# A change to a kernel

A Trainium2 kernel in Tile. Each change is traced through the code before it is run; then its result is given, and at the end why.

## The inputs

From the reference program:

~~~python
D_MODEL = 1024
BATCH = 1
SEQ = 128
DEPTH = 1
DEC_BATCH = 1
DEC_SEQ = 512
PAST_LEN = 256
GRID_W = 64
ML_HEADS = 4
ML_HEAD_DIM = D_MODEL // ML_HEADS
ML_WIDTH = ML_HEADS * ML_HEAD_DIM
DA_HEADS = 8
DA_HEAD_DIM = D_MODEL // (2 * DA_HEADS)
DA_V_DIM = 2 * DA_HEAD_DIM
DA_QK_WIDTH = 2 * DA_HEADS * DA_HEAD_DIM
DA_WIDTH = DA_HEADS * DA_V_DIM
D_FF = 2816
N_MOD = 9
N_GATE_COLS = 4 * ML_HEADS
CHUNK = 128
Q_BLOCK = 128
ROPE_BASE = 10000.0
EPS = 1e-6
IN_SIZES = (ML_WIDTH, ML_WIDTH, ML_WIDTH, ML_WIDTH, N_GATE_COLS,
            DA_QK_WIDTH, DA_QK_WIDTH, DA_WIDTH, D_MODEL, D_MODEL)
D_IN = 4 * ML_WIDTH + N_GATE_COLS + 2 * DA_QK_WIDTH + DA_WIDTH + 2 * D_MODEL
kernel_name = 'diffusion_hybrid_mlstm_diffattn_step'
~~~

The reference program's inputs, by name, type and shape:

~~~text
x_prompt: float32 [1, 128, 1024]
x_sample: float32 [1, 512, 1024]
c: float32 [1, 1024]
cache_k: float32 [1, 1, 256, 8, 2, 64]
cache_v: float32 [1, 1, 256, 8, 128]
state_C: float32 [1, 1, 2, 4, 256, 256]
state_n: float32 [1, 1, 2, 4, 256]
state_m: float32 [1, 1, 2, 4]
c_ctx: float32 [1024]
w_ada: float32 [1, 1024, 9216]
b_ada: float32 [1, 9216]
g_norm: float32 [1, 3, 1024]
ffn1_w1: float32 [1, 1024, 2816]
ffn1_w3: float32 [1, 1024, 2816]
ffn1_w2: float32 [1, 2816, 1024]
ffn2_w1: float32 [1, 1024, 2816]
ffn2_w3: float32 [1, 1024, 2816]
ffn2_w2: float32 [1, 2816, 1024]
w_in: float32 [1, 1024, 9232]
b_gate: float32 [1, 16]
g_qn: float32 [1, 64]
g_kn: float32 [1, 64]
lam_q1: float32 [1, 64]
lam_k1: float32 [1, 64]
lam_q2: float32 [1, 64]
lam_k2: float32 [1, 64]
g_sub: float32 [1, 128]
g_mh: float32 [1, 4, 256]
w_br_m: float32 [1, 1024, 1024]
w_br_d: float32 [1, 1024, 1024]
w_out: float32 [1, 1024, 1024]
~~~

## The kernel

This version passes the check below. Parts that the changes do not touch are left out, as marked.

~~~python
from contextlib import ExitStack
import concourse.bass as bass
import concourse.tile as tile
from concourse import mybir
from concourse._compat import with_exitstack
F32 = mybir.dt.float32
F32R = mybir.dt.float32r
AF = mybir.ActivationFunctionType
ALU = mybir.AluOpType
AX = mybir.AxisListType
PSUM = bass.MemoryType.PSUM
DRAM = bass.MemoryType.DRAM
D = 1024
F = 2816
NS = 512
NP = 128
T = NS + NP
HALF = T // 2
KT = D // 128
FB = F // 256
EPS = 1e-6
LAM_INIT = 0.8 - 0.6
SEGS = (((0, HALF, 0),), ((HALF, NS, 0), (NS, T, 1)))
NEG = -1.0e30
@with_exitstack
def tile_trunk(ctx: ExitStack, tc: tile.TileContext, a: dict):
    nc = tc.nc
    act = nc.scalar.activation
    vec = nc.vector
    pool_e = nc.gpsimd
    def tt(eng, out, in0, in1, op):
        eng.tensor_tensor(out=out, in0=in0, in1=in1, op=op)
    def stt(out, in0, scalar, in1, op0, op1):
        vec.scalar_tensor_tensor(out=out, in0=in0, scalar=scalar, in1=in1, op0=op0, op1=op1)
    def ts(out, in0, s1, op0, s2=None, op1=None):
        if s2 is None:
            vec.tensor_scalar(out=out, in0=in0, scalar1=s1, scalar2=None, op0=op0)
# ... lines 38 to 44 stand in the diff
    hp = ctx.enter_context(tc.tile_pool(name="hh", bufs=1))
    dp = ctx.enter_context(tc.tile_pool(name="scratch", bufs=1, space=DRAM))
    def load(pool, shape, src, **kw):
        t = pool.tile(shape, F32, **kw)
        nc.sync.dma_start(out=t, in_=src)
        return t
    cT = load(cp, [128, KT, 2], a["cT"], name="cT")
    sel = load(cp, [128, 2], a["sel"], name="sel")
    b_ada = load(cp, [128, 72], a["b_ada"], name="b_ada")
    g_norm = load(cp, [128, 3, KT], a["g_norm"], name="g_norm")
    ones = cp.tile([128, 128], F32, name="ones")
    vec.memset(ones, 1.0)
    ident = cp.tile([128, 128], F32, name="ident")
    identr = cp.tile([128, 128], F32R, name="identr")
    mod = cp.tile([128, 72, 2], F32, name="mod")
    scale = cp.tile([128, 3, KT, 2], F32, name="scale")
    half_m = cp.tile([128, 2, KT, 2], F32, name="half_m")
    def m_of(j):
        return mod[:, j * KT : (j + 1) * KT, :]
# ... lines 64 to 69 stand in the diff
        raw = load_raw(src)
        act(h, raw, AF.Copy)
        tt(l_eng or pool_e, lo, raw, h.bitcast(F32), ALU.subtract)
        return h, lo
    def split_w(src, pool=None, tag="w", l_eng=None):
        p = pool or wp
        h = p.tile([128, 2048], F32R, tag=tag + "H", name="wH")
        lo = p.tile([128, 2048], F32R, tag=tag + "L", name="wL")
        return split_into(h, lo, src, l_eng)
    def mm3(ps, lh, ll, rh, rl, first, last):
        nc.tensor.matmul(ps, lh, rh, start=first, stop=False)
        nc.tensor.matmul(ps, lh, rl, start=False, stop=False)
        nc.tensor.matmul(ps, ll, rh, start=False, stop=last)
    def newton_rsqrt(y, v, tmp):
# ... lines 84 to 112 stand in the diff
        for s0, s1, j in SEGS[hf]:
            t = tmp.tile([128, HALF], F32, tag="nt", name="nt", bufs=2)
            tv = t[:, : s1 - s0]
# ... lines 116 to 187 stand in the diff
                    p = psum.tile([128, 512], F32, tag="mm", name="ps_y")
                    p = p[:, :HALF]
                    for f in range(2):
# ... lines 191 to 198 stand in the diff
        fp = ph.enter_context(tc.tile_pool(name="ffn1", bufs=1))
        psum = ph.enter_context(tc.tile_pool(name="ps1", bufs=8, space=PSUM))
        x_all = xp.tile([128, KT, T], F32, name="x")
        for hf in range(2):
            nc.sync.dma_start(out=x_all[:, :, half(hf)], in_=a["x"][:, :, half(hf)])
        x = [x_all[:, d, :] for d in range(KT)]
        cpad = fp.tile([128, KT, 32], F32, name="cpad")
# ... lines 206 to 212 stand in the diff
                fp.tile([128, 2048], F32R, tag="w3H", name="w3H", bufs=2),
                fp.tile([128, 2048], F32R, tag="w3L", name="w3L", bufs=2),
# ... lines 215 to 222 stand in the diff
            t = ada_tags[k]
            raw = load(fp, [128, 2048], a["w_ada_k"][k], tag=t, name="raw_a", bufs=2 if t[:2] == "w3" else 1)
            ps = psum.tile([128, 512], F32, tag="mm", name="ps_a")
            for kk in range(KT):
                q = 32 * (kk % 4)
                nc.tensor.matmul(
# ... lines 229 to 235 stand in the diff
                nc.tensor.matmul(ps2[:, 2 * i : 2 * i + 2], mrow[:, i * 128 : (i + 1) * 128], sel, start=True, stop=True)
                ts(mod[:, ct, :], ps2[:, 2 * i : 2 * i + 2], b_ada[:, ct : ct + 1], ALU.add)
            scale_of(0, 1, k, k + 1)
            for hf in range(2):
                norm_apply(x, 0, 0, hf, k, rs[hf], *hh, fp)
        csil = fp.tile([128, 2, D], F32, name="csil")
        junk = fp.tile([128, D], F32, name="junk")
        def mod_tile(gi):
            raw = load_raw(a["w_ada_c"][gi])
            for i in range(2):
                ct = 16 + 2 * gi + i
                for v in range(2):
                    vec.tensor_tensor_reduce(
                        out=junk, in0=raw[:, i * D : (i + 1) * D], in1=csil[:, v, :], op0=ALU.mult, op1=ALU.add,
# ... lines 250 to 256 stand in the diff
                vec.tensor_copy(identr, ident)
                act(csil, csil, AF.Silu)
# ... lines 259 to 279 stand in the diff
        p = psum.tile([128, 512], F32, tag="mm", name="ps_t")
        p = p[:, :256]
        tok = slice(i * 128, (i + 1) * 128)
        for k in range(KT):
            mm3(p, hH[:, k, tok], hL[:, k, tok], wh[:, k * 256 : (k + 1) * 256], wl[:, k * 256 : (k + 1) * 256], k == 0, k == KT - 1)
        evac(p, i)
    def feat_unit(psum, w, mt, hf, evac, z=None):
        wh, wl = w
        zH, zL = z or (hH, hL)
        cs = half(hf)
        p = psum.tile([128, 512], F32, tag="mm", name="ps_p")
        p = p[:, :HALF]
        for k in range(KT):
            col = k * 256 + mt * 128
            mm3(p, wh[:, col : col + 128], wl[:, col : col + 128], zH[:, k, cs], zL[:, k, cs], k == 0, k == KT - 1)
        evac(p, mt, hf)
# ... lines 296 to 303 stand in the diff
        def one(self):
            g = self.q[0]
            self.prefetch(0)
            self.prefetch(1)
            cost, f = g[1].pop(0)
            f(g[2])
            if not g[1]:
# ... lines 311 to 326 stand in the diff
    def tok_units(psum, evac):
        return [(2.6, lambda w, i=i: tok_unit(psum, w, i, evac)) for i in range(5)]
    def feat_units(psum, evac, z=None):
        return [
            (3.3, lambda w, mt=mt, hf=hf: feat_unit(psum, w, mt, hf, evac, z)) for mt in range(2) for hf in range(2)
        ]
    aT_dram = dp.tile([128, KT, T], F32, name="aT_dram")
    zT_dram = dp.tile([128, KT, T], F32, name="zT_dram")
    v_dram = dp.tile([4, 128, 5, 256], F32, name="v_dram")
    o_dram = dp.tile([128, KT, T], F32, name="o_dram")
    gm_dram = dp.tile([128, KT, T], F32, name="gm_dram")
    gd_dram = dp.tile([128, KT, T], F32, name="gd_dram")
    nm_dram = dp.tile([64, T], F32, name="nm_dram")
# ... lines 340 to 346 left out
    psum = att.enter_context(tc.tile_pool(name="ps2", bufs=5, space=PSUM))
    ps_s = att.enter_context(tc.tile_pool(name="ps2s", bufs=1, space=PSUM))
    fill = Fill()
    def gate_rows(gt):
        raw = load(gt, [128, KT, 128], a["w_g"], name="wg_raw")
        wgH = gt.tile([128, KT, 128], F32R, name="wgH")
        wgL = gt.tile([128, KT, 128], F32R, name="wgL")
        act(wgH, raw, AF.Copy)
        tt(pool_e, wgL, raw, wgH.bitcast(F32), ALU.subtract)
        b_g = load(gt, [128, 1], a["b_gate"], name="b_g")
        m0 = load(gt, [64, 1], a["state_m"], name="m0")
        def row(name):
            return gt.tile([64, T], F32, name=name)
        fg, ig = row("fg"), row("ig")
        for hf in range(2):
            cs = half(hf)
            p = psum.tile([128, 512], F32, tag="mm", name="ps_g")
            p = p[:, :HALF]
            for k in range(KT):
                mm3(p, wgH[:, k, :], wgL[:, k, :], hH[:, k, cs], hL[:, k, cs], k == 0, k == KT - 1)
            act(fg[:, cs], p[0:64], AF.Identity, bias=b_g[0:64])
            act(ig[:, cs], p[64:128], AF.Identity, bias=b_g[64:128])
# ... lines 369 to 371 left out
        act(e, e, AF.Ln, bias=1.0)
        stt(lf, fg, 0.0, e, ALU.min, ALU.subtract)
# ... lines 374 to 377 left out
        vec.tensor_tensor_scan(out=b[0:4], data0=keep[0:4], data1=lf[0:4], initial=0.0, op0=ALU.mult, op1=ALU.add)
        vec.tensor_tensor_scan(out=b[32:36, ::-1], data0=keep[32:36, ::-1], data1=lf[32:36, ::-1], initial=0.0, op0=ALU.mult, op1=ALU.add)
        tt(vec, u, ig, b, ALU.subtract)
# ... lines 381 to 385 left out
        for d0, fl in ((0, False), (32, True)):
            r = slice(d0, d0 + 4)
            for c0, c1, init in ((0, 512, m0[r, 0:1]), (512, 640, 0.0)):
                def v(t):
                    w = t[r, c0:c1]
                    return w[:, ::-1] if fl else w
                vec.tensor_tensor_scan(out=v(M), data0=v(A), data1=v(u), initial=init, op0=ALU.add, op1=ALU.max)
# ... lines 393 to 396 left out
        tt(vec, mn, Ml, bl, ALU.add)
# ... lines 398 to 404 left out
        tt(vec, dc, MP, Ml, ALU.subtract)
# ... lines 406 to 409 left out
        ts(nM, M, -1.0, ALU.mult)
        nc.sync.dma_start(out=nm_dram, in_=nM)
        QA = gt.tile([128, T], F32, name="QA")
        QB = gt.tile([128, T], F32, name="QB")
# ... lines 414 to 416 left out
        tt(vec, r3(e), r3(u), Ml[:, :, None].to_broadcast([64, 5, 128]), ALU.subtract)
        act(QA[64:128], e, AF.Exp)
        tt(vec, r3(ig), r3(nM), MP[:, :, None].to_broadcast([64, 5, 128]), ALU.add)
        act(QB[0:64], ig, AF.Exp)
        tt(vec, b, nM, b, ALU.subtract)
# ... lines 422 to 424 left out
    def gate_cols(QA, QB):
        for i in range(5):
            p = psum.tile([128, 512], F32, tag="mm", name="ps_c")
            for j, Q in enumerate((QA, QB)):
# ... lines 429 to 460 left out
    def qk_norm_rope(raw, tab):
        A, B, g = tab
        sq = ap.tile([128, 5, 256], F32, tag="pk", name="sq", bufs=2)
        act(sq, raw, AF.Square)
        ss = ap.tile([128, 20], F32, tag="ss", name="ss", bufs=2)
        vec.tensor_reduce(out=ss, in_=sq.rearrange("p t (g d) -> p (t g) d", d=64), axis=AX.X, op=ALU.add)
        rs = rstd_of(ap, ss, 1.0 / 64, [128, 20], "qk")
# ... lines 468 to 483 left out
    def project_q(pr):
        q_tok[pr] = t = ap.tile([128, 5, 256], F32, tag="qtok", name="q_tok")
        def evac(p, i):
            act(t[:, i, :], p, AF.Copy)
            if i == 4:
                qk_norm_rope(t, tabs[0])
        return a["w_dq"][pr], tok_units(psum, evac)
    def project_k(pr):
        k_tok[pr] = t = ap.tile([128, 5, 256], F32, tag="ktok", name="k_tok")
        def evac(p, i):
            act(t[:, i, :], p, AF.Copy)
            if i == 4:
                qk_norm_rope(t, tabs[1])
                nc.sync.dma_start(out=a["new_k"][:, pr * 256 : (pr + 1) * 256], in_=t[:, 4, :])
        return a["w_dk"][pr], tok_units(psum, evac)
    def project_v(pr):
        v_tok[pr] = t = ap.tile([128, 7, 256], F32, tag="vtok", name="v_tok")
        nc.sync.dma_start(out=t[:, 4:6, :], in_=a["cache_v"][:, :, pr * 256 : (pr + 1) * 256])
        def evac(p, i):
            act(t[:, i if i < 4 else 6, :], p, AF.Copy)
            if i == 4:
                nc.sync.dma_start(out=a["new_v"][:, pr * 256 : (pr + 1) * 256], in_=t[:, 6, :])
        return a["w_dv"][pr], tok_units(psum, evac)
    class Head:
        def __init__(self, hd):
            self.hd = hd
            self.pr, self.h = divmod(hd, 2)
            self.s = {}
        def pack(self):
            hs = slice(self.h * 128, (self.h + 1) * 128)
            qv = q_tok[self.pr][:, :, hs].rearrange("p t (c d) -> p t c d", c=2)
            kv = k_tok[self.pr][:, :, hs].rearrange("p t (c d) -> p t c d", c=2)
            qpk = ap.tile([128, 5, 4, 64], F32R, tag="pk", name="qpk", bufs=2)
            act(qpk[:, :, 0::3, :], qv, AF.Copy)
            tt(vec, qpk[:, :, 1:3, :], qv, qpk[:, :, 0::3, :].bitcast(F32), ALU.subtract)
            self.qT = ap.tile([128, 2, T], F32R, tag="qT", name="qT")
            self.kH = ap.tile([128, 2, 896], F32R, tag="kH", name="kH")
            self.kL = ap.tile([128, 2, 896], F32R, tag="kL", name="kL")
            def transposes(pk, dst, cols_of, ev):
                for i0, n in ((0, 2), (2, 2), (4, 1)):
                    p = psum.tile([128, 2, 2, 128], F32R, tag="mm", name="ps_qkT")
# ... lines 525 to 529 left out
            def ev_a(o, i):
                act(o, i, AF.Copy)
# ... lines 532 to 536 left out
            for i in range(2):
                act(kpk[:, :, i::2, :], kv, AF.Copy)
            for i in range(2):
                tt(vec, kp2[:, :, i::2, :], kv, kpk[:, :, i::2, :].bitcast(F32), ALU.subtract)
            def kt(pk, dst, ev):
                for i0, n in ((0, 2), (2, 2), (4, 1)):
                    p = psum.tile([128, 2, 2, 128], F32R, tag="mm", name="ps_qkT")
# ... lines 544 to 551 left out
            act(self.kH[:, :, 512:768], ck, AF.Copy)
            tt(pool_e, self.kL[:, :, 512:768], ck, self.kH[:, :, 512:768].bitcast(F32), ALU.subtract)
            self.ao = ap.tile([128, 5, 128], F32, tag="ao", name="ao")
        def scores(self, qi):
            s = ps_s.tile([128, 1536], F32, tag="sc", name="sc")
            qs = slice(qi * 128, (qi + 1) * 128)
# ... lines 558 to 576 left out
            ts(nm, mx, -0.125, ALU.mult)
            p0 = ap.tile([128, 768], F32, tag="p0", name="p0", bufs=2)
            p1 = ap.tile([128, 768], F32, tag="p1", name="p1")
            for c, p in enumerate((p0, p1)):
                act(p[:, :w], sv[:, c, :], AF.Exp, bias=nm[:, c : c + 1], scale=0.125, accum_out=sm[:, c : c + 1])
            vec.reciprocal(rc, sm)
            stt(r, sm[:, 0:1], nlam, rc[:, 1:2], ALU.mult, ALU.mult)
            stt(p0[:, :w], p1[:, :w], r, p0[:, :w], ALU.mult, ALU.add)
            self.s[qi] = (p0, rc)
        def turn(self, qi):
# ... lines 587 to 589 left out
            for k0 in range(0, nk, 4):
                n = min(4, nk - k0)
                p = psum.tile([128, 4, 128], F32, tag="mm", name="ps_wT")
                for k in range(n):
                    nc.tensor.transpose(p[:, k, :], p0[:, (k0 + k) * 128 : (k0 + k + 1) * 128], ident)
                if k0 == 0:
                    act(wT[:, :n, :], p[:, :n, :], AF.Copy)
# ... lines 597 to 599 left out
        def values(self, qi):
            wT, rc = self.s.pop(qi)
            nk = 6 if qi < 4 else 1
            p = psum.tile([128, 512], F32, tag="mm", name="ps_o")
            p = p[:, :128]
            for k in range(nk):
                kk = k if qi < 4 else 6
                nc.tensor.matmul(p, wT[:, k, :], v_tok[self.pr][:, kk, self.h * 128 : (self.h + 1) * 128], start=k == 0, stop=k == nk - 1)
            ts(self.ao[:, qi, :], p, rc[:, 0:1], ALU.mult)
        def finish_norm(self):
            ao = self.ao
            sq = ap.tile([128, 5, 128], F32, tag="asq", name="asq")
            act(sq, ao, AF.Square)
            ss = ap.tile([128, 5], F32, tag="ass", name="ass")
            vec.tensor_reduce(out=ss, in_=sq, axis=AX.X, op=ALU.add)
            rs = rstd_of(ap, ss, 1.0 / 128, [128, 5], "ao")
            tt(vec, ao, ao, rs[:, :, None].to_broadcast([128, 5, 128]), ALU.mult)
        def finish(self):
            aT = ap.tile([128, T], F32, tag="asq", name="aT")
            for i0, n in ((0, 4), (4, 1)):
                p = psum.tile([128, 4, 128], F32, tag="mm", name="ps_aT")
                for i in range(n):
# ... lines 622 to 636 stand in the diff
    mqT, mkT = pairs("q", "mqT"), pairs("k", "mkT")
    def q_evac(h):
        return lambda p, mt, hf: act(mqT[h][:, mt, half(hf)], p, AF.Copy, scale=0.0625)
    def k_evac(h):
        return lambda p, mt, hf: vec.tensor_copy(mkT[h][:, mt, half(hf)], p)
    def v_evac(h):
        def f(p, i):
            t = ap.tile([128, HALF], F32, tag="stage", name="stage", bufs=2)
            act(t[:, 0:256], p, AF.Copy)
            nc.sync.dma_start(out=v_dram[h][:, i, :], in_=t[:, 0:256])
        return f
    def o_evac(h):
        def f(p, mt, hf):
            t = ap.tile([128, HALF], F32, tag="stage", name="stage", bufs=2)
            act(t, p, AF.Exp, scale=-1.0)
# ... lines 652 to 657 stand in the diff
        if qi == 0:
            pr, hh_ = divmod(h, 2)
            if hh_ == 0:
# ... lines 661 to 671 stand in the diff
        if n > 0:
            hp_, qp = seq[n - 1]
            P = heads[hp_]
            P.turn(qp)
            fill.run(3.0)
            P.values(qp)
            if qp == 4:
                P.finish_norm()
                if hp_ % 2 == 1:
                    fill.run_through(project_v(hp_ // 2 + 1))
                else:
                    fill.run(3.0)
                P.finish()
        fill.run(4.0 if qi < 4 else 1.0)
    P = heads[7]
    P.turn(4)
    fill.run(3.0)
    P.values(4)
    P.finish_norm()
    fill.drain()
# ... lines 692 to 694 left out
    mp = ml.enter_context(tc.tile_pool(name="ml", bufs=1))
    psum = ml.enter_context(tc.tile_pool(name="ps3", bufs=8, space=PSUM))
    mask = load(mp, [128, 2, 128], a["mask"], name="mask")
    def gate_evac(dst, g):
        def f(p, mt, hf):
            t = mp.tile([128, HALF], F32, tag="stage", name="stage", bufs=3)
            act(t, p, AF.Copy)
            nc.sync.dma_start(out=dst[:, 2 * g + mt, half(hf)], in_=t)
        return f
    for g in range(4):
        fill.granule(a["w_gm"][g], feat_units(psum, gate_evac(gm_dram, g)))
        fill.granule(a["w_gd"][g], feat_units(psum, gate_evac(gd_dram, g)))
    class Memory:
        def __init__(self, h):
            self.h = h
        def load(self):
# ... lines 711 to 716 left out
            for d in range(2):
# ... lines 718 to 720 left out
                tt(pool_e, self.P[:, :, d, :], self.P[:, :, d, :], mask[:, d, None, :].to_broadcast([128, 5, 128]), ALU.add)
# ... lines 722 to 725 left out
        def prep(self, i):
            h = self.h
            q, k = mqT[h], mkT[h]
            tok = slice(i * 128, (i + 1) * 128)
            p = psum.tile([128, 512], F32, tag="mm", name="ps_k")
            for dt in range(2):
                nc.tensor.transpose(p[:, dt * 128 : (dt + 1) * 128], k[:, dt, tok], ident)
            act(self.ktok[:, i, :], p[:, 0:256], AF.Copy)
            p = psum.tile([128, 512], F32, tag="mm", name="ps_st")
# ... lines 735 to 737 left out
            for d in range(2):
                act(self.P[:, i, d, :], self.P[:, i, d, :], AF.Exp, bias=cols[:, i, 0, 4 * d + h : 4 * d + h + 1])
            tt(vec, self.P[:, i], p[:, None, :].to_broadcast([128, 2, 128]), self.P[:, i], ALU.mult)
        def cell(self, i, d, accumulate, inter, update):
# ... lines 742 to 744 left out
            p1 = psum.tile([128, 512], F32, tag="mm", name="ps_n1")
            p1 = p1[:, :258]
            nc.tensor.matmul(p1, self.P[:, i, d, :], va[:, i, :], start=True, stop=True)
            tok = slice(i * 128, (i + 1) * 128)
            num = p1
            if inter:
                p2 = psum.tile([128, 512], F32, tag="mm", name="ps_n2")
# ... lines 752 to 755 left out
                act(num, p2, AF.Copy, scale=cols[:, i, 2, hd : hd + 1])
                tt(vec, num, p1, num, ALU.add)
            if update:
                wv_ = mp.tile([128, 258], F32, tag="wv", name="wv", bufs=2)
                act(wv_, va[:, i, :], AF.Copy, scale=cols[:, i, 1, hd : hd + 1])
# ... lines 761 to 764 left out
                for dt in range(2):
                    p3 = psum.tile([128, 512], F32, tag="mm", name="ps_u")
                    p3 = p3[:, :258]
                    nc.tensor.matmul(p3, self.ktok[:, i, dt * 128 : (dt + 1) * 128], wv_, start=True, stop=True)
                    if inter:
                        stt(new[:, dt, :], C[:, dt, :], decay[:, 32 * d + h, i : i + 1], p3, ALU.mult, ALU.add)
                    else:
                        act(new[:, dt, :], p3, AF.Copy)
# ... lines 773 to 784 left out
        def stats(self):
# ... lines 786 to 790 left out
            ss = mp.tile([128, 5], F32, tag="hss", name="hss")
# ... lines 792 to 795 left out
        def finish(self, i):
            hs, so = self.hs, self.so
            stt(hs[:, i, :], hs[:, i, :], self.rs[:, i : i + 1], self.g, ALU.mult, ALU.mult)
            p = psum.tile([128, 512], F32, tag="mm", name="ps_hT")
            for dt in range(2):
                nc.tensor.transpose(p[:, dt * 128 : (dt + 1) * 128], hs[:, i, dt * 128 : (dt + 1) * 128], ident)
            tok = slice(i * 128, (i + 1) * 128)
            tt(vec, so[:, :, tok], p[:, 0:256].rearrange("p (a b) -> p a b", a=2), so[:, :, tok], ALU.mult)
# ... lines 804 to 808 left out
    for i in range(5):
        mem[0].prep(i)
        fill.run(1.0)
    for h in range(4):
# ... lines 813 to 821 left out
        for j, st in enumerate(steps):
            if st[0] == 4 and st[1] == 0 and h < 3:
                mem[h + 1].load_c()
            m.cell(*st)
            if later:
                later.pop(0)()
            fill.run(2.0)
        for f in later:
            f()
        m.stats()
    fill.drain()
    y1 = pairs("q", "y1")
    x_pairs = pairs("k", "x")
    x = [x_pairs[d // 2][:, d % 2, :] for d in range(KT)]
    def operand(pool, src, tiles):
        zH, zL = tiles
        for d in range(KT):
            t = pool.tile([128, T], F32, tag="zst", name="zst", bufs=3)
            nc.sync.dma_start(out=t, in_=src[:, d, :])
            act(zH[:, d, :], t, AF.Copy)
            tt(vec if d % 2 else pool_e, zL[:, d, :], t, zH[:, d, :].bitcast(F32), ALU.subtract)
    def gate_of(pool, src, g, mt, hf):
        t = pool.tile([128, HALF], F32, tag="stage", name="sig", bufs=3)
        nc.sync.dma_start(out=t, in_=src[:, 2 * g + mt, half(hf)])
        act(t, t, AF.Sigmoid)
        return t
    def d_evac(pool, g):
        def f(p, mt, hf):
            t = gate_of(pool, gd_dram, g, mt, hf)
            tt(vec, y1[g][:, mt, half(hf)], p, t, ALU.mult)
        return f
    aHL = hh_tiles(hp)
    operand(mp, aT_dram, aHL)
    fill.granule(a["w_brd"][0], feat_units(psum, d_evac(mp, 0), aHL))
    for i in range(5):
        fill.run(3.0)
        mem[3].finish(i)
    fill.drain()
    ml.close()
    mix.close()
    psum = ctx.enter_context(tc.tile_pool(name="ps4", bufs=8, space=PSUM))
    zp = ctx.enter_context(tc.tile_pool(name="zz", bufs=1))
    with tc.tile_pool(name="gate", bufs=1) as gp:
        for g in range(1, 4):
            fill.granule(a["w_brd"][g], feat_units(psum, d_evac(gp, g), aHL))
        fill.run(13.0)
        zHL = hh_tiles(zp)
        operand(gp, zT_dram, zHL)
        fill.run(30.0)
        yH, yL = hh_tiles(hp)
        def m_evac(g):
            def f(p, mt, hf):
                cs = half(hf)
                t = gate_of(gp, gm_dram, g, mt, hf)
                tt(vec, t, p, t, ALU.mult)
                tt(vec, t, t, y1[g][:, mt, cs], ALU.add)
                d = 2 * g + mt
                act(yH[:, d, cs], t, AF.Copy)
                tt(pool_e, yL[:, d, cs], t, yH[:, d, cs].bitcast(F32), ALU.subtract)
            return f
        for g in range(4):
            fill.granule(a["w_brm"][g], feat_units(psum, m_evac(g), zHL))
        for g in range(4):
            nc.sync.dma_start(out=x_pairs[g], in_=x_dram[:, 2 * g : 2 * g + 2, :])
        fill.drain()
    with tc.tile_pool(name="ffn2", bufs=1) as fp:
        class Halves:
            def __init__(self, lo, hi):
                self.t = (lo, hi)
# ... lines 891 to 894 left out
        W = [split_w(a["w_out"][g]) for g in range(2)]
        W.append(split_w(a["w_out"][2], fp, "w2"))
        raw = load_raw(a["w_out"][3])
        t = [qk_pool.tile([128, 1024], F32R, tag=f"q{i}", name="wo") for i in range(4)]
        for i in range(2):
            r = raw[:, i * 1024 : (i + 1) * 1024]
            act(t[i], r, AF.Copy)
            tt(pool_e, t[2 + i], r, t[i].bitcast(F32), ALU.subtract)
        W.append((Halves(t[0], t[1]), Halves(t[2], t[3])))
# ... lines 904 to 915 stand in the diff
        def g_tiles2():
            return (
# ... lines 918 to 927 stand in the diff
}
def lay_out(inputs):
    import numpy as np
    i = {k: np.asarray(v) for k, v in inputs.items()}
    f32 = np.float32
    o = {}
    def cols(w):
        return w.reshape(8, 128, w.shape[1] // 256, 256).transpose(2, 1, 0, 3)
    def rows(w):
        return w.reshape(w.shape[0] // 256, 2, 128, 1024).transpose(0, 2, 1, 3)
    x = np.concatenate([i["x_sample"][0], i["x_prompt"][0]], 0)
    o["x"] = x.T.reshape(8, 128, 640).transpose(1, 0, 2)
# ... lines 940 to 948 left out
    o["b_ada"] = i["b_ada"][0].reshape(72, 128).T
# ... lines 950 to 952 left out
    o["w_ada_c"] = wa[:, 2048:].T.reshape(28, 2, 128, 1024).transpose(0, 2, 1, 3)
    for s, n in (("a", "ffn1"), ("b", "ffn2")):
        o["w1" + s] = cols(i[n + "_w1"][0])
        o["w3" + s] = cols(i[n + "_w3"][0])
        o["w2" + s] = rows(i[n + "_w2"][0])
    w = i["w_in"][0]
    at = 0
    for n, width in (("mq", 1024), ("mk", 1024), ("mv", 1024), ("mo", 1024), ("g", 16), ("dq", 1024), ("dk", 1024), ("dv", 1024), ("gm", 1024), ("gd", 1024)):
        s = w[:, at : at + width]
        at += width
        if n != "g":
            o["w_" + n] = cols(s)
            continue
# ... lines 966 to 1007 left out
    s, t = np.arange(128)[:, None], np.arange(128)[None, :]
    mask[:, 0][s > t] = NEG
    mask[:, 1][s < t] = NEG
    o["mask"] = mask
    return {k: np.ascontiguousarray(v) for k, v in o.items()}
def build(nc, shapes):
    a = {}
    for n, s in shapes.items():
# ... lines 1016 to 1022 stand in the diff
    c = r["new_c"].transpose(0, 1, 3, 2, 4).reshape(1, 1, 2, 4, 256, 258)
    return (
        y[512:].reshape(1, 128, 1024).copy(), y[:512].reshape(1, 512, 1024).copy(),
        r["new_k"].reshape(1, 1, 128, 8, 2, 64), r["new_v"].reshape(1, 1, 128, 8, 128),
        c[..., :256].copy(), c[..., 256].copy(), r["new_m"].reshape(1, 1, 2, 4),
    )
def kernel(**inputs):
    import concourse.bacc as _bacc
# ... lines 1031 to 1033 left out
    build(nc, {k: v.shape for k, v in o.items()})
    r = _run(nc, [{"in_" + k: v for k, v in o.items()}], core_ids=[0])
    return unpack({n: r.results[0]["out_" + n] for n in _OUTS})
~~~

## The check

Each version is built for the chip and then run in the instruction-level simulator with its race detector on. The run must end, and the outputs must be finite and agree with the reference within bounds. A version can fail by a data race, a semaphore race, a deadlock, NaN or inf, wrong values, a read of memory that it has not written, or a refusal by the build. The simulator fills memory that was never written with NaN and refuses most reads of bytes that still belong to an earlier tile. Tile gives a tile its slot at its first write; tiles of one tag take their slots in the order in which the code first writes them, while other ready work may be reordered; a deadlock over slots is found when the kernel is built. The race detector takes semaphore waits and drains, with what follows from them, as order. Queue order serves between TensorE's matmuls and transposes, except in the row-tile case below; on another engine it does not order a compute instruction's write after an earlier compute instruction's read, whatever the distance. It also counts as data races, when nothing orders them, two engines on one PSUM bank and 32-partition quadrant, reads included; two matmuls from different row tiles of one tiling mode into one bank and quadrant; and two Pool instructions in which different Q7 cores both read or both write the same 16 partitions, the cores being counted from each operand's start partition. A wait on an engine's compute instruction covers its earlier compute instructions. Most reads of SBUF or PSUM bytes last written under another tensor's name are refused, padding included.

## Change 1, to the kernel above

~~~diff
--- before.py
+++ after.py
@@ -38,7 +38,7 @@
         else:
             vec.tensor_scalar(out=out, in0=in0, scalar1=s1, scalar2=s2, op0=op0, op1=op1)
     def natural_log_exp():
-        nc.scalar.preload_act_table_set("natural_log_exp_and_others")
+        tc.keep_in_program_order(nc.scalar.preload_act_table_set("natural_log_exp_and_others"))
     cp = ctx.enter_context(tc.tile_pool(name="const", bufs=1))
     rawp = ctx.enter_context(tc.tile_pool(name="raw", bufs=2))
     wp = ctx.enter_context(tc.tile_pool(name="wring", bufs=2))
@@ -64,6 +64,8 @@
     def scale_of(n, j, d0=0, d1=KT):
         for v in range(2):
             stt(scale[:, n, d0:d1, v], m_of(j)[:, d0:d1, v], 1.0, g_norm[:, n, d0:d1], ALU.add, ALU.mult)
+    def half(hf):
+        return slice(hf * HALF, (hf + 1) * HALF)
     def load_raw(src):
         return load(rawp, [128, 2048], src, tag="raw", name="raw")
     def split_into(h, lo, src, l_eng=None):
@@ -84,29 +86,31 @@
         stt(tmp, y, -0.5, y, ALU.mult, ALU.mult)
         tt(vec, tmp, tmp, v, ALU.mult)
         stt(y, tmp, 1.5, y, ALU.add, ALU.mult)
-    def rstd_of(pool, ss, inv_n, shape, tag, bufs=1):
+    def rstd_of(pool, ss, inv_n, shape, tag, bufs=1, ybufs=1):
         v = pool.tile(shape, F32, tag=tag + "v", name="rv", bufs=bufs)
-        y = pool.tile(shape, F32, tag=tag + "y", name="ry", bufs=bufs)
+        y = pool.tile(shape, F32, tag=tag + "y", name="ry", bufs=max(bufs, ybufs))
         t = pool.tile(shape, F32, tag=tag + "t", name="rt", bufs=bufs)
         ts(v, ss, inv_n, ALU.mult, EPS, ALU.add)
         act(t, v, AF.Ln)
         act(y, t, AF.Exp, scale=-0.5)
         newton_rsqrt(y, v, t)
         return y
-    def norm_stats(x, hf, tmp, psum):
-        c0 = hf * HALF
-        acc = tmp.tile([128, HALF], F32, tag="nacc", name="nacc", bufs=1)
-        for d in range(KT):
-            xs = x[d][:, c0 : c0 + HALF]
+    class Stats:
+        def __init__(self, x, hf, tmp, psum):
+            self.x, self.hf, self.tmp, self.psum = x, hf, tmp, psum
+            self.acc = tmp.tile([128, HALF], F32, tag="nacc", name="nacc", bufs=2)
+        def add(self, d):
+            xs = self.x[d][:, half(self.hf)]
             if d == 0:
-                act(acc, xs, AF.Square)
-            else:
-                sq = tmp.tile([128, HALF], F32, tag="nsq", name="nsq", bufs=2)
-                act(sq, xs, AF.Square)
-                tt(vec, acc, acc, sq, ALU.add)
-        ps = psum.tile([128, 512], F32, tag="mm", name="ps_ss")
-        nc.tensor.matmul(ps[:, :HALF], ones, acc, start=True, stop=True)
-        return rstd_of(tmp, ps[:, :HALF], 1.0 / D, [128, HALF], f"n{hf}")
+                act(self.acc, xs, AF.Square)
+                return
+            sq = self.tmp.tile([128, HALF], F32, tag="nsq", name="nsq", bufs=2)
+            act(sq, xs, AF.Square)
+            tt(vec, self.acc, self.acc, sq, ALU.add)
+        def rstd(self):
+            ps = self.psum.tile([128, 512], F32, tag="mm", name="ps_ss")
+            nc.tensor.matmul(ps[:, :HALF], ones, self.acc, start=True, stop=True)
+            return rstd_of(self.tmp, ps[:, :HALF], 1.0 / D, [128, HALF], "nr", ybufs=2)
     def norm_apply(x, n, m_shift, hf, d, rs, hH, hL, tmp):
         c0 = hf * HALF
         shift = m_of(m_shift)
@@ -116,72 +120,41 @@
             stt(tv, x[d][:, s0:s1], scale[:, n, d, j : j + 1], rs[:, s0 - c0 : s1 - c0], ALU.mult, ALU.mult)
             sh = shift[:, d, j : j + 1]
             act(hH[:, d, s0:s1], tv, AF.Identity, bias=sh)
-            stt(hL[:, d, s0:s1], tv, sh, hH[:, d, s0:s1].bitcast(F32), ALU.add, ALU.subtract)
+            if d % 2 == 0:
+                stt(hL[:, d, s0:s1], tv, sh, hH[:, d, s0:s1].bitcast(F32), ALU.add, ALU.subtract)
+            else:
+                act(tv, tv, AF.Identity, bias=sh)
+                tt(pool_e, hL[:, d, s0:s1], tv, hH[:, d, s0:s1].bitcast(F32), ALU.subtract)
     def hh_tiles(pool):
         return (
             pool.tile([128, KT, T], F32R, tag="hH", name="hH"),
             pool.tile([128, KT, T], F32R, tag="hL", name="hL"),
         )
-    def norm_half(x, n, m_shift, hf, hh, tmp, psum):
-        rs = norm_stats(x, hf, tmp, psum)
-        for d in range(KT):
-            norm_apply(x, n, m_shift, hf, d, rs, *hh, tmp)
     def add_residual(x, ps, d, hf, gate):
         c0 = hf * HALF
         for s0, s1, j in SEGS[hf]:
             stt(x[d][:, s0:s1], ps[:, s0 - c0 : s1 - c0], gate[:, d, j : j + 1], x[d][:, s0:s1], ALU.mult, ALU.add)
-    def half(hf):
-        return slice(hf * HALF, (hf + 1) * HALF)
-    def ffn(x, hh, w1, w3, w2, gate, fp, psum, w3_tiles, g_tiles, before=None, first_block=None, last_half=None):
+    def ffn(x, hh, w1, w3, w2, gate, fp, psum, w3_tiles, g_tiles, between=None, first_block=None, last=None):
         hH, hL = hh
+        units = [(f, hf) for hf in range(2) for f in range(2)]
         def weights(b):
             return split_w(w1[b]), split_into(*w3_tiles(b), w3[b])
-        nxt = weights(0)
-        for b in range(FB):
-            W1, W3 = nxt
-            W2 = None if b == 0 and first_block is not None else split_w(w2[b], fp, "w2")
-            gH, gL = g_tiles()
-            units = [(f, hf) for f in range(2) for hf in range(2)]
-            def glu(f, hf, ps):
-                cs = half(hf)
-                g = fp.tile([128, HALF], F32, tag="g", name="g", bufs=2)
-                act(g, ps[0], AF.Silu)
-                tt(vec, g, ps[1], g, ALU.mult)
-                act(gH[:, f, cs], g, AF.Copy)
-                tt(vec, gL[:, f, cs], g, gH[:, f, cs].bitcast(F32), ALU.subtract)
-            def acc_tiles():
-                r = []
-                for i in range(2):
-                    p = psum.tile([128, 512], F32, tag="mm", name="ps_f")
-                    r.append(p[:, :HALF])
-                return r
-            def step(ps, f, hf, k):
-                cs = half(hf)
-                col = k * 256 + f * 128
-                for p, (wh, wl) in zip(ps, (W1, W3)):
-                    mm3(p, wh[:, col : col + 128], wl[:, col : col + 128], hH[:, k, cs], hL[:, k, cs], k == 0, k == KT - 1)
-            if b == 0 and first_block is not None:
-                ps = [acc_tiles() for _ in units[:3]]
-                for k in range(KT):
-                    first_block(k)
-                    for (f, hf), p in zip(units, ps):
-                        step(p, f, hf, k)
-                for (f, hf), p in zip(units, ps):
-                    glu(f, hf, p)
-                units = units[3:]
-                W2 = split_w(w2[b], fp, "w2")
-            for f, hf in units:
-                ps = acc_tiles()
-                for i in range(2):
-                    wh, wl = (W1, W3)[i]
-                    for k in range(KT):
-                        col = k * 256 + f * 128
-                        mm3(ps[i], wh[:, col : col + 128], wl[:, col : col + 128], hH[:, k, half(hf)], hL[:, k, half(hf)], k == 0, k == KT - 1)
-                glu(f, hf, ps)
-            if b + 1 < FB:
-                nxt = weights(b + 1)
-            if before is not None:
-                before(b)
+        def acc_tiles():
+            return [psum.tile([128, 512], F32, tag="mm", name="ps_f")[:, :HALF] for _ in range(2)]
+        def up(p, w, f, hf, k):
+            col = k * 256 + f * 128
+            cs = half(hf)
+            mm3(p, w[0][:, col : col + 128], w[1][:, col : col + 128], hH[:, k, cs], hL[:, k, cs], k == 0, k == KT - 1)
+        def glu(g2, f, hf, ps):
+            gH, gL = g2
+            cs = half(hf)
+            g = fp.tile([128, HALF], F32, tag="g", name="g", bufs=2)
+            act(g, ps[0], AF.Silu)
+            tt(vec, g, ps[1], g, ALU.mult)
+            act(gH[:, f, cs], g, AF.Copy)
+            tt(vec, gL[:, f, cs], g, gH[:, f, cs].bitcast(F32), ALU.subtract)
+        def down(b, g2, W2):
+            gH, gL = g2
             for hf in range(2):
                 cs = half(hf)
                 for d in range(KT):
@@ -191,8 +164,48 @@
                         col = f * D + d * 128
                         mm3(p, W2[0][:, col : col + 128], W2[1][:, col : col + 128], gH[:, f, cs], gL[:, f, cs], f == 0, f == 1)
                     add_residual(x, p, d, hf, gate)
+                    if b == FB - 1:
+                        last.final(d, hf)
                 if b == FB - 1:
-                    last_half(hf)
+                    last.half(hf)
+        nxt = weights(0)
+        held = None
+        for b in range(FB):
+            W = nxt
+            g2 = g_tiles()
+            todo = units
+            if b == 0 and first_block is not None:
+                todo = units[3:]
+                ps = [acc_tiles() for _ in units[:3]]
+                for k in range(KT):
+                    first_block(k)
+                    for (f, hf), p in zip(units, ps):
+                        for i in range(2):
+                            up(p[i], W[i], f, hf, k)
+                for (f, hf), p in zip(units, ps):
+                    glu(g2, f, hf, p)
+            for n, (f, hf) in enumerate(todo):
+                ps = acc_tiles()
+                for i in range(2):
+                    for k in range(KT):
+                        up(ps[i], W[i], f, hf, k)
+                glu(g2, f, hf, ps)
+                if between is not None:
+                    between(b, n)
+                if n == 0 and b + 1 < FB:
+                    nxt = weights(b + 1)
+            if b == 0 and first_block is not None:
+                held = (b, g2, split_w(w2[b], fp, "w2"))
+                continue
+            if held is None:
+                down(b, g2, split_w(w2[b], fp, "w2"))
+            elif b < FB - 1:
+                down(*held)
+                held = (b, g2, split_w(w2[b], fp, "w2"))
+            else:
+                W2 = split_w(w2[b])
+                down(*held)
+                down(b, g2, W2)
     x_dram = dp.tile([128, KT, T], F32, name="x_dram")
     with ExitStack() as ph:
         xp = ph.enter_context(tc.tile_pool(name="x1", bufs=1))
@@ -206,7 +219,12 @@
         vec.memset(cpad, 0.0)
         act(cpad[:, :, 0:2], cT, AF.Silu)
         natural_log_exp()
-        rs = [norm_stats(x, hf, fp, psum) for hf in range(2)]
+        rs = []
+        for hf in range(2):
+            st = Stats(x, hf, fp, psum)
+            for d in range(KT):
+                st.add(d)
+            rs.append(st.rstd())
         hh = hh_tiles(hp)
         def w3_tiles(b):
             return (
@@ -215,8 +233,8 @@
             )
         def g_tiles():
             return (
-                fp.tile([128, 2, T], F32R, tag="gH", name="gH"),
-                fp.tile([128, 2, T], F32R, tag="gL", name="gL"),
+                fp.tile([128, 2, T], F32R, tag="gH", name="gH", bufs=2),
+                fp.tile([128, 2, T], F32R, tag="gL", name="gL", bufs=2),
             )
         ada_tags = ("w2H", "w2L", "w3H", "w3L") * 2
         def first_block(k):
@@ -229,7 +247,7 @@
                     ps[q : q + 32, :256], cpad[:, kk, :], raw[:, kk * 256 : (kk + 1) * 256],
                     start=kk < 4, stop=kk >= 4, tile_position=(0, q),
                 )
-            mrow = fp.tile([128, 256], F32, tag="mrow", name="mrow", bufs=2)
+            mrow = fp.tile([128, 256], F32, tag="mrow", name="mrow")
             vec.tensor_copy(mrow, ps[:, :256])
             ps2 = psum.tile([128, 512], F32, tag="mm", name="ps_at")
             for i, ct in enumerate((KT + k, k)):
@@ -250,7 +268,7 @@
                         scale=1.0, scalar=0.0, accum_out=mod[:, ct, v : v + 1],
                     )
                 ts(mod[:, ct, :], mod[:, ct, :], b_ada[:, ct : ct + 1], ALU.add)
-        def mod_block(b):
+        def mod_block(b, n):
             if b == 0:
                 nc.sync.dma_start(out=csil, in_=a["c_rows"].partition_broadcast(128))
                 nc.sync.dma_start(out=ident, in_=a["ident"])
@@ -259,21 +277,30 @@
                 for gi in range(4):
                     mod_tile(gi)
                 ts(half_m[:, 0], m_of(2), 0.5, ALU.mult)
-            elif b <= 8:
-                for gi in range(3 * b + 1, 3 * b + 4):
-                    mod_tile(gi)
-            if b == 8:
+                return
+            i = 4 * (b - 1) + n
+            if i < 24:
+                mod_tile(4 + i)
+            if i == 23:
                 scale_of(1, 4)
                 scale_of(2, 7)
                 ts(half_m[:, 1], m_of(8), 0.5, ALU.mult)
         hh2 = []
-        def last_half(hf):
-            if hf == 0:
-                natural_log_exp()
-                hh2.extend(hh_tiles(hp))
-            norm_half(x, 1, 3, hf, hh2, fp, psum)
-            nc.sync.dma_start(out=x_dram[:, :, half(hf)], in_=x_all[:, :, half(hf)])
-        ffn(x, hh, a["w1a"], a["w3a"], a["w2a"], half_m[:, 0], fp, psum, w3_tiles, g_tiles, mod_block, first_block, last_half)
+        stats = []
+        class ToMixing:
+            def final(self, d, hf):
+                if d == 0:
+                    stats.append(Stats(x, hf, fp, psum))
+                stats[hf].add(d)
+            def half(self, hf):
+                if hf == 0:
+                    natural_log_exp()
+                    hh2.extend(hh_tiles(hp))
+                rs = stats[hf].rstd()
+                for d in range(KT):
+                    norm_apply(x, 1, 3, hf, d, rs, *hh2, fp)
+                nc.sync.dma_start(out=x_dram[:, :, half(hf)], in_=x_all[:, :, half(hf)])
+        ffn(x, hh, a["w1a"], a["w3a"], a["w2a"], half_m[:, 0], fp, psum, w3_tiles, g_tiles, mod_block, first_block, ToMixing())
     hH, hL = hh2
     def tok_unit(psum, w, i, evac):
         wh, wl = w
@@ -296,8 +323,14 @@
     class Fill:
         def __init__(self):
             self.q = []
+            self.due = 0.0
         def granule(self, src, units):
-            self.q.append([src, list(units), None])
+            g = [src, list(units), None]
+            self.q.append(g)
+            return g
+        def through(self, g):
+            while g[1]:
+                self.due -= self.one()
         def prefetch(self, i):
             if i < len(self.q) and self.q[i][2] is None:
                 self.q[i][2] = split_w(self.q[i][0])
@@ -311,16 +344,16 @@
                 self.q.pop(0)
             return cost
         def run(self, us):
-            while us > 0 and self.q:
-                us -= self.one()
+            self.due += us
+            while self.due > 0 and self.q:
+                self.due -= self.one()
         def run_through(self, granule):
             i = 0
             while i < len(self.q) and self.q[i][2] is not None:
                 i += 1
             g = [granule[0], list(granule[1]), None]
             self.q.insert(i, g)
-            while g[1]:
-                self.one()
+            self.through(g)
         def drain(self):
             while self.q:
                 self.one()
@@ -622,15 +655,17 @@
                     nc.tensor.transpose(p[:, i, :], self.ao[:, i0 + i, :], ident)
                 act(aT[:, i0 * 128 : (i0 + n) * 128], p.rearrange("p a b -> p (a b)")[:, : n * 128], AF.Copy, scale=gs)
             nc.sync.dma_start(out=aT_dram[:, self.hd, :], in_=aT)
-    for p in (project_q, project_k, project_v):
-        fill.granule(*p(0))
+    (src_q, u_q), (src_k, u_k) = project_q(0), project_k(0)
+    w_q, w_k = split_w(src_q), split_w(src_k)
+    for w, units in ((w_q, u_q[:2]), (w_k, u_k[:2]), (w_q, u_q[2:]), (w_k, u_k[2:])):
+        for _, f in units:
+            f(w)
     with tc.tile_pool(name="gates", bufs=1) as gt:
+        fill.granule(*project_v(0))
         fill.prefetch(0)
-        fill.run(2 * 2.6)
         Q = gate_rows(gt)
-        fill.run(20.0)
+        fill.drain()
         gate_cols(*Q)
-        fill.drain()
     qk_pool = ctx.enter_context(tc.tile_pool(name="mlqk", bufs=1, side="right"))
     def pairs(tag, name):
         return [qk_pool.tile([128, 2, T], F32, tag=f"{tag}{i}", name=name) for i in range(4)]
@@ -652,6 +687,7 @@
             nc.sync.dma_start(out=o_dram[:, 2 * h + mt, half(hf)], in_=t)
         return f
     heads = [Head(hd) for hd in range(8)]
+    qk_next = None
     seq = [(h, qi) for h in range(8) for qi in range(5)]
     for n, (h, qi) in enumerate(seq):
         H = heads[h]
@@ -661,11 +697,13 @@
                 fill.granule(a["w_mq"][pr], feat_units(psum, q_evac(pr)))
                 fill.granule(a["w_mk"][pr], feat_units(psum, k_evac(pr)))
                 fill.granule(a["w_mv"][pr], tok_units(psum, v_evac(pr)))
+                if qk_next is not None:
+                    fill.through(qk_next)
             H.pack()
             if hh_ == 1:
                 if pr < 3:
                     fill.granule(*project_q(pr + 1))
-                    fill.granule(*project_k(pr + 1))
+                    qk_next = fill.granule(*project_k(pr + 1))
                 fill.granule(a["w_mo"][pr], feat_units(psum, o_evac(pr)))
             fill.run(6.0)
         H.scores(qi)
@@ -904,12 +942,19 @@
         m5 = m_of(5)
         hh = hh_tiles(zp)
         for hf in range(2):
+            st = Stats(x, hf, fp, psum)
+            def evac(p, mt, hf):
+                d = 2 * g + mt
+                add_residual(x, p, d, hf, m5)
+                st.add(d)
             for g in range(4):
                 for mt in range(2):
-                    feat_unit(psum, W[g], mt, hf, lambda p, mt, hf: add_residual(x, p, 2 * g + mt, hf, m5), (yH, yL))
+                    feat_unit(psum, W[g], mt, hf, evac, (yH, yL))
             if hf == 0:
                 natural_log_exp()
-            norm_half(x, 2, 6, hf, hh, fp, psum)
+            rs = st.rstd()
+            for d in range(KT):
+                norm_apply(x, 2, 6, hf, d, rs, *hh, fp)
         def w3_tiles2(b):
             t = hp.tile([128, 2, 2048], F32R, tag=("hH", "hL")[b % 2], name="w3")
             return t[:, 0], t[:, 1]
@@ -918,10 +963,12 @@
                 qk_pool.tile([128, 2, T], F32R, tag="q0", name="gH"),
                 qk_pool.tile([128, 2, T], F32R, tag="q1", name="gL"),
             )
-        def store(hf):
-            for d in range(KT):
+        class Store:
+            def final(self, d, hf):
                 nc.sync.dma_start(out=a["y"][:, d, half(hf)], in_=x[d][:, half(hf)])
-        ffn(x, hh, a["w1b"], a["w3b"], a["w2b"], half_m[:, 1], fp, psum, w3_tiles2, g_tiles2, last_half=store)
+            def half(self, hf):
+                pass
+        ffn(x, hh, a["w1b"], a["w3b"], a["w2b"], half_m[:, 1], fp, psum, w3_tiles2, g_tiles2, last=Store())
 _OUTS = {
     "y": (128, 8, 640), "new_k": (128, 1024), "new_v": (128, 1024),
     "new_c": (2, 4, 128, 2, 258), "new_m": (2, 4, 1),
@@ -1016,7 +1063,7 @@
         a[n] = nc.dram_tensor("in_" + n, s, F32, kind="ExternalInput").ap()
     for n, s in _OUTS.items():
         a[n] = nc.dram_tensor("out_" + n, s, F32, kind="ExternalOutput").ap()
-    with tile.TileContext(nc) as tc:
+    with tile.TileContext(nc, schedule_with_timeline_sim=True) as tc:
         tile_trunk(tc, a)
 def unpack(r):
     y = r["y"].transpose(2, 1, 0).reshape(640, 1024)
~~~

### Trace

1. The hunks in order.
 - `natural_log_exp` wraps its preload in `tc.keep_in_program_order`.
 - `half` moves up.
 - `rstd_of` gains `ybufs`. `norm_stats` becomes `Stats`: tag nacc has 2 slots, and tags nrv/nry/nrt replace n0*/n1*.
 - `norm_apply` sends odd `d` through ACT and Pool.
 - `ffn` is reordered: the down product is held one block back, and the last W2 goes into the weight ring.
 - gH/gL get two slots, mrow gets one.
 - `mod_block(b, n)` now issues one tile per unit.
 - `ToMixing` and `Store` replace the callbacks.
 - `Fill` gets `due`, `through` and a returned granule.
 - The first q/k projections are interleaved, and v and the gates are reordered.
 - `qk_next` is added.
 - Stats move into the output projection.
 - `schedule_with_timeline_sim=True` is set.

2. Names first. `Stats.add` calls `half(self.hf)`, and `half` is defined before use. `ToMixing` and `Store` each define a method `half` and also call `half(hf)` in a method body. Python skips class scope there, so the call reaches the slice function of `tile_trunk`. `x`, `fp` and `rs` are rebound only after the first ffn is traced. In the output projection, `evac` reads `g` and `st` when called, and `feat_unit` calls it at once, so `d = 2 * g + mt` gives 0..7 in order, with `st.add(0)` first.

3. Does SBUF hold phase one? Bytes per partition, padded to 32:
 - const: 64+32+288+96+512·3+576+192+128 = 2912.
 - raw 2·8192 = 16384; ring 4·8192 = 32768; hh 2·20480 = 40960; x 20480. Running sum 113504.
 - ffn1: cpad 1024, w3 32768, w2 16384, gH/gL 4·5120 = 20480, g 2560, nacc 2560, nsq 2560, nr 4·1280 = 5120, nt 2560, mrow 1024, csil 8192, junk 4096. Sum 99328.
 - Total 212832. The Trainium skill's SBUF page leaves 224−16, about 208 KiB.

 It fits with next to nothing to spare. With mrow still at two slots it would not. Any const tile in the omitted lines is unseen, so this is the tightest spot, but the printed lines fit.

4. Slots of the statistics. `rs` keeps two `ry` tiles alive through `first_block`; nry has max(1, 2) = 2 slots. nrv and nrt have one slot each, and the second `rstd` takes them after the first Newton step. At the end, the third and fourth `ry` follow the last reads of `rs[0]` and `rs[1]`. The third nacc follows the first `ps_ss` matmul. No cycle arises.

5. The odd branch of `norm_apply`. ACT writes hH from tv, then `act(tv, tv, AF.Identity, bias=sh)` overwrites tv. The second instruction writes what the first reads on one engine. The framework tracks write-after-read on a tile and generates the semaphores, so the order comes from there rather than from the queue. Pool then reads tv and hH, both in SBUF, and writes hL. hH is the rounded form of the same sum, so tv−hH is the right remainder. All operands start at partition 0, so each Q7 core keeps to its own lanes.

6. ffn1, b=0. Three units hold six PSUM tiles, and ps_a and ps_at make eight of eight. Unit 3 is traced after their glus. `between(0, 0)` runs mod tiles 0..3, which write ct 16..23, exactly `m_of(2)`, before `half_m[:, 0]`. Then weights(1) is taken. `split_w(w2[0], fp, "w2")` follows the raw_a tiles of that tag. b=0 is held.

7. b=1. g(1) takes the second slot. After its units, `down(0)` frees g(0) and W2(0), and only then is w2[1] split into the single w2 slot. b=5: g(5) takes the slot freed by g(3), since `down(3)` was traced in block 4; down(4) follows. b=10: g(10) takes g(8)'s slot. `W2 = split_w(w2[b])` takes the ring slot of W1(9), whose readers are traced earlier. down(9) and then down(10) follow. Is any block lost? 0 through 10 each appear once.

8. Weight prefetch. `nxt = weights(b + 1)` after unit 0 of b needs the ring slot of b−1, whose units all precede it. In ffn2, w3 alternates hH/hL, and b+1 replaces b−1, finished by then. There `held` stays None, so every block goes down at once. g_tiles2 has one slot per tag, refilled after the previous down. No tile waits on a later reader.

9. Modulation. For b=1..6 and n=0..3, i = 0..23, so gi = 4..27 and ct = 24..79? Correction: ct = 16 + 2·27 + 1 = 71 at most, inside 72. At i=23, `scale_of(1, 4)`, `scale_of(2, 7)` and `half_m[:, 1]` follow all writes. Every modulation column that the last block reads exists by then.

10. The last down of ffn1. `final` squares x[d] right after its final residual for that half. `half(0)` allocates new hh in the single hp slots, and all `up` reads of the old hh precede every down of b=10. `stats[0]` and `stats[1]` are appended in hf order. The x_dram transfer follows the residuals. `Store.final` likewise sends each final slice of x, which nothing writes again.

11. First projections. w_q and w_k fill the two ring slots. Token units run 0,1 of q, 0,1 of k, 2..4 of q, 2..4 of k, so each i==4 evacuation still finds tiles 0..3 written. Prefetching v then waits only for w_q, whose readers are already traced. `fill.drain()` completes v(0) before the gates pool closes, and `gate_cols(*Q)` runs while gt is still open.

12. Could `due` leave something undone? At h=2, `fill.through(qk_next)` runs before `H.pack()`. Granules queued by `granule` keep their order, so project_q(1) ends before project_k(1). Nothing else there guarantees it, and a middle pair, h=4, repeats the pattern with a fresh `qk_next`. v uses `run_through`, after `P.values(4)` has read the old v_tok. A negative `due` only delays units, and a positive one only advances them.

13. Later phases with shifted counts. `fill.drain()` stands before y1, before `ml.close()` and before the gate pool closes. If the twelve w_brd units are unfinished after run(13.0) and run(30.0), the m_evac units still come after them, so yH's first write follows the last read of aHL. x_pairs replaces mkT after the memory phase. Order of tracing holds for any `due`.

14. `keep_in_program_order` and the timeline option alter scheduling. By the stated contract, dependencies and slot order are kept under reordering. The printed lines show no access that lacks an edge.

15. Weighing. No race, unwritten read or wrong index emerged. The riskiest new access is the double-buffered g with its held down product; `down(*held)`, traced before the next `split_w(w2[b], fp, "w2")`, closes it. What remains is the very thin SBUF margin, which a hidden const tile could consume (a build refusal), and the new scheduling mode. The forecast is that the version passes.

Verdict before the run: it passes the check (chance of passing: 79 in 100).

### Result

The version passed the check.

## Why change 1 passed

A near version read memory that it had not written, or went out of bounds:

~~~text
RuntimeError: Attempt to read data for sbuf tensor k_tok_9103 (id: 757) accessed memory that's potentially conflicting with
  - k_tok_7707 (line 521, id: 607)
~~~

From that version to this one:

~~~diff
--- before.py
+++ after.py
@@ -326,5 +326,10 @@
             self.due = 0.0
         def granule(self, src, units):
-            self.q.append([src, list(units), None])
+            g = [src, list(units), None]
+            self.q.append(g)
+            return g
+        def through(self, g):
+            while g[1]:
+                self.due -= self.one()
         def prefetch(self, i):
             if i < len(self.q) and self.q[i][2] is None:
@@ -349,6 +354,5 @@
             g = [granule[0], list(granule[1]), None]
             self.q.insert(i, g)
-            while g[1]:
-                self.due -= self.one()
+            self.through(g)
         def drain(self):
             while self.q:
@@ -684,4 +688,5 @@
         return f
     heads = [Head(hd) for hd in range(8)]
+    qk_next = None
     seq = [(h, qi) for h in range(8) for qi in range(5)]
     for n, (h, qi) in enumerate(seq):
@@ -693,9 +698,11 @@
                 fill.granule(a["w_mk"][pr], feat_units(psum, k_evac(pr)))
                 fill.granule(a["w_mv"][pr], tok_units(psum, v_evac(pr)))
+                if qk_next is not None:
+                    fill.through(qk_next)
             H.pack()
             if hh_ == 1:
                 if pr < 3:
                     fill.granule(*project_q(pr + 1))
-                    fill.granule(*project_k(pr + 1))
+                    qk_next = fill.granule(*project_k(pr + 1))
                 fill.granule(a["w_mo"][pr], feat_units(psum, o_evac(pr)))
             fill.run(6.0)
~~~

The weakest place is the single-slot `ktok` tile. `project_k(pr + 1)` only queues the units that write it, while the next even head's `H.pack()` reads it. The near version left their completion to the time budget, and its `run_through` charges each `project_v` (5 × 2.6 = 13.0) to `due`.

Recounted from the code, one pair's q, k, m and o units cost 78.6, and its part up to the last k unit 65.4. The net budget at `H.pack()` is 76 for h=2, 142 for h=4 and 208 for h=6. The needs are 65.4, 144.0 and 222.6. At h=4 the last k unit still starts, since 141.4 is below 142. At h=6 the last q unit starts at 207.0 and ends at 209.6, so no k unit has run.

The message fits: `k_tok_9103` is read while its bytes still belong to `k_tok_7707`. That the failing read is the h=6 pack is likely, as the message names no head.

In the passing version `fill.through(qk_next)` stands before `H.pack()` and runs the queue until that k granule is empty. The queue is worked from the front, so the q granule ahead of it is finished too. The rule, that a tile gets its slot at its first write and most reads of an earlier tile's bytes are refused, is the stated check's.

The trace in hindsight. The forecast was right. Step 12 decided it: it asked whether `due` could leave units undone and closed that with `fill.through(qk_next)` before `H.pack()`, noting that "Nothing else there guarantees it". The near run confirms this. The step did not count the budget, so it did not see that the shortfall comes only at h=6.

Step 3's 212832 bytes recount correctly. Its doubt about unseen const tiles and step 15's about the new scheduling mode rested on left-out lines and unknown builder behaviour. The pass settles both for this build only, and says nothing about the chip.

To carry over. When queued producer work is paced by a running cost budget, sum the budget against the queued costs up to every consumer, the last one included, and look for a line that forces completion before the read.
